# A change to a kernel

A Trainium2 kernel in raw Bass. Each change is traced through the code before it is run; then its result is given, and at the end why.

## The inputs

From the reference program:

~~~python
D_MODEL = 1024
BATCH = 1
SEQ = 256
DEPTH = 2
DEC_BATCH = 8
DEC_SEQ = 1
PAST_LEN = 2048
PAGE_SIZE = 128
RWKV_HEADS = 8
RWKV_HEAD_DIM = 64
RWKV_WIDTH = RWKV_HEADS * RWKV_HEAD_DIM
DECAY_LORA = 64
ICLR_LORA = 64
GATE_LORA = 128
GN_EPS = 64e-5
MLA_HEADS = 8
QK_NOPE_DIM = 64
QK_ROPE_DIM = 32
V_HEAD_DIM = 64
MLA_WIDTH = MLA_HEADS * V_HEAD_DIM
Q_LORA = 256
KV_LORA = 128
ROPE_THETA = 10000.0
MLA_SCALE = (QK_NOPE_DIM + QK_ROPE_DIM) ** -0.5
Q_BLOCK = 128
RWKV_PROJ = 3 * RWKV_WIDTH + DECAY_LORA + ICLR_LORA + GATE_LORA
MLA_PROJ = Q_LORA + KV_LORA + QK_ROPE_DIM
IN_PROJ = RWKV_PROJ + MLA_PROJ
MIX_WIDTH = RWKV_WIDTH + MLA_WIDTH
N_MEM = 256
MEM_HEADS = 4
MEM_HEAD_DIM = D_MODEL // MEM_HEADS
D_FF = 2816
RMS_EPS = 1e-6
kernel_name = 'hymba_rwkv7_mla_macaron_step'
~~~

The reference program's inputs, by name, type and shape:

~~~text
x_prompt: float32 [1, 256, 1024]
x_sample: float32 [8, 1, 1024]
cache_ckv: float32 [2, 160, 128, 128]
cache_krope: float32 [2, 160, 128, 32]
state_wkv: float32 [2, 8, 8, 64, 64]
state_shift: float32 [2, 8, 1792]
cache_mem_k: float32 [2, 8, 256, 4, 256]
cache_mem_v: float32 [2, 8, 256, 4, 256]
page_table: int32 [8, 16]
mem_prompt: float32 [1, 256, 1024]
norm_ffn1: float32 [2, 1024]
ffn1_w_gate: float32 [2, 1024, 2816]
ffn1_w_up: float32 [2, 1024, 2816]
ffn1_w_down: float32 [2, 2816, 1024]
norm_mix: float32 [2, 1024]
w_in: float32 [2, 1024, 2208]
shift_mu: float32 [2, 1792]
rwkv_w0: float32 [2, 512]
rwkv_w_up: float32 [2, 64, 512]
rwkv_a0: float32 [2, 512]
rwkv_a_up: float32 [2, 64, 512]
rwkv_g_up: float32 [2, 128, 512]
rwkv_k_k: float32 [2, 512]
rwkv_k_a: float32 [2, 512]
rwkv_r_k: float32 [2, 8, 64]
rwkv_gn_w: float32 [2, 512]
rwkv_gn_b: float32 [2, 512]
mla_q_norm: float32 [2, 256]
mla_w_uq: float32 [2, 256, 768]
mla_kv_norm: float32 [2, 128]
mla_w_uk: float32 [2, 128, 8, 64]
mla_w_uv: float32 [2, 128, 8, 64]
w_out: float32 [2, 1024, 1024]
norm_cross: float32 [2, 1024]
norm_mem: float32 [2, 1024]
mem_w_q: float32 [2, 1024, 1024]
mem_w_k: float32 [2, 1024, 1024]
mem_w_v: float32 [2, 1024, 1024]
mem_w_o: float32 [2, 1024, 1024]
norm_ffn2: float32 [2, 1024]
ffn2_w_gate: float32 [2, 1024, 2816]
ffn2_w_up: float32 [2, 1024, 2816]
ffn2_w_down: float32 [2, 2816, 1024]
norm_final: float32 [1024]
~~~

## The kernel

This version passes the check below. Parts that the changes do not touch are left out, as marked.

~~~python
from contextlib import ExitStack
import numpy as np
import concourse.bass as bass
from concourse import mybir
ALU = mybir.AluOpType
ACT = mybir.ActivationFunctionType
AX = mybir.AxisListType
F32 = mybir.dt.float32
I32 = mybir.dt.int32
P = 128
DEPTH, D, SEQ, NS = 2, 1024, 256, 8
NT = SEQ + NS
# ... lines 13 to 15 left out
H, HD = 8, 64
NJ = H // 2
RW = 14
NOPE, ROPE, CL = 64, 32, 128
QT = 2
PAST, PAGE = 2048, 128
JS = PAST // P
PER = 8
# ... lines 24 to 26 left out
MLA_SCALE = (NOPE + ROPE) ** -0.5
# ... lines 28 to 51 left out
class Signal:
    def __init__(self, name, sem, total, where, unit):
# ... lines 54 to 56 left out
    def by(self, instruction, times=1):
        instruction.then_inc(self.sem, self.unit)
        self.count[self.where["phase"]] += times
# ... lines 60 to 62 left out
    def at(self, k):
        phase = self.where["phase"]
        if phase == "before":
            return self.sem, self.unit * k
        if phase == "after":
            return self.sem, self.unit * (self.base + DEPTH * self.per + k)
        return self.sem, self.where["layer"] * (self.unit * self.per) + (k + self.base) * self.unit
# ... lines 70 to 72 left out
    def by(self, instruction):
        self.shared.by(instruction)
        self.place = self.shared.count["layer"]
    def at(self, k):
        return self.shared.at(self.place)
MILESTONES = {
    "tensor_milestones": "ckv_turned qs_ready snew_ready kk_norm sv_turned so_turned gn_mean bonus_ready gn_var "
                         "gate_up",
    "vector_milestones": "cq_ready ckv_ready kr_ready qs_out kk_raw logw_ready sv_ready state_ready so_ready so_out "
# ... lines 82 to 88 left out
        self.engine, self.done = engine, done
    def __call__(self, instruction, signal=None):
        signal = signal or self.done
# ... lines 92 to 94 left out
class Region:
    def __init__(self, tensor, start, end):
        self.tensor, self.at, self.end = tensor, start, end
    def take(self, *dims, parts=P):
        n = int(np.prod(dims))
        assert self.at + n <= self.end, (self.at, n, self.end)
        ap = self.tensor[0:parts, self.at:self.at + n]
        self.at += n
        if len(dims) > 1:
            names = "abcd"[:len(dims)]
            ap = ap.rearrange(f"p ({' '.join(names)}) -> p {' '.join(names)}",
                              **{x: d for x, d in zip(names[1:], dims[1:])})
        return ap
def build(nc, t, totals):
# ... lines 109 to 111 left out
    def signal(name):
        if name in MILESTONE_OF:
            if name not in milestones:
                milestones[name] = Milestone(signal(MILESTONE_OF[name]), totals.get(name, 1))
            return milestones[name]
        if name not in signals:
            unit = 16 if "loaded" in name or "spread" in name or name == "stored" else 1
            signals[name] = Signal(name, ctx.enter_context(nc.semaphore(name)), totals.get(name, (0, 0)), where, unit)
        return signals[name]
    def sbuf(name, shape, dtype=F32):
        return ctx.enter_context(nc.sbuf_tensor(name, shape, dtype))
    with ctx:
        ctx.enter_context(nc.allow_non_contiguous_dma("small strided pieces"))
        bank = [ctx.enter_context(nc.psum_tensor(f"bank{i}", [P, 512], F32)) for i in range(8)]
# ... lines 126 to 128 left out
        ones = sbuf("ones", [P, P])
# ... lines 130 to 136 left out
        shift0 = sbuf("shift0", [P, RW, NS])
# ... lines 138 to 140 left out
        ARENA = 25140
        arena = sbuf("arena", [P, ARENA])
# ... lines 143 to 155 left out
        ident = c("ident")
        r = Region(arena, 0, ARENA)
        hidden = r.take(KF, NT)
        silu = r.take(2, NT)
        r = Region(arena, 0, ARENA)
# ... lines 161 to 191 stand in the diff
        iclr = r.take(NJ, NT)
        kk = r.take(NJ, NT)
        AR = r.take(NJ, 2, P)
        Bt = r.take(NJ, P)
# ... lines 196 to 211 left out
        r = Region(arena, SOLVE, ARENA)
# ... lines 213 to 215 left out
        S = r.take(32, HD)
        St = r.take(32, HD)
        r = Region(arena, MIX + 4 * (NJ * NT), ARENA)
# ... lines 219 to 226 left out
        r = Region(arena, SOLVE, ARENA)
# ... lines 228 to 232 left out
        r = Region(arena, 0, ARENA)
# ... lines 234 to 239 left out
        m_prob_t = r.take(MH, 2, SEQ)
# ... lines 241 to 246 left out
        def mm(out, lhsT, rhs, start=True, stop=True):
            return nc.tensor.matmul(out, lhsT, rhs, start=start, stop=stop)
        def tp(out, in_, n=P):
            return nc.tensor.transpose(out, in_, ident[0:n, 0:n])
        kept = {}
        def wait_apart(engine, *waits):
            for s, value in waits:
                engine.wait_ge(s, value)
            if engine.engine in kept:
                engine.reg_alu(kept[engine.engine], kept[engine.engine], 16 * 3, ALU.bitwise_and)
# ... lines 257 to 298 left out
        def _(pool):
            chain = Chain(pool, signal("pool_step"))
            stored = signal("stored")
            where["phase"] = "before"
            signal("index_loaded").by(pool.dma_start(rows_idx[:], t["pages"]))
            signal("index_loaded").by(pool.dma_start(part_idx[:], t["page_part"]))
            ckv_rows = t["cache_ckv"].rearrange("l n (e t) c -> (l n e) (t c)", e=PER)
# ... lines 306 to 315 stand in the diff
                where["layer"] = layer
                wait_apart(pool, signal("mix_added").at(0),
                           signal("cross_added").at(0))
# ... lines 319 to 321 left out
                gather(0)
                gather(1)
                wait_apart(pool, signal("ckv_ready").at(1),
# ... lines 325 to 335 stand in the diff
                signal("state_loaded").by(
                    pool.dma_start(S, t["state_wkv"][layer].rearrange("b h (a v) k -> (b h a) v k", a=2)))
                wait_apart(pool, signal("sv_tok_ready").at(1))
# ... lines 339 to 341 left out
                for n in range(6):
                    src = vec_dram[n].rearrange("b (h k) -> (b h) k", h=H)
                    src = src.rearrange("p (o k) -> p o k", o=1).broadcast_to([NS * H, 2, HD])
# ... lines 345 to 355 left out
                for T in range(2):
                    for n in range(1, LEVELS):
# ... lines 358 to 361 left out
                        for g in range(2):
                            ins = nc.gpsimd.tensor_tensor(
                                Ml[:, 4 * g:4 * g + 4, :], MR_b[:, 4 * g:4 * g + 4, 0:P],
                                c("lvl", LEVELS)[:, n:n + 1, :].broadcast_to([P, 4, P]), ALU.mult)
# ... lines 366 to 399 left out
        def _(pe):
            def sum_squares(n, into=6):
                pe.wait_ge(*signal("sq_ready").at(n))
                for k in range(KD):
                    last = mm(bank[into][:, 0:NT], ones[:], sq[:, k, :], k == 0, k == KD - 1)
# ... lines 405 to 440 left out
            def mixing():
                pe.wait_ge(*signal("h_ready").at(2))
                for n in range(18):
# ... lines 444 to 446 left out
                    if n == 5:
                        pe.wait_ge(*signal("mla_sq_ready").at(2))
                        for k in range(QT):
                            last = mm(bank[4][:, 0:NT], ones[:], sq[:, k, :], k == 0, k == QT - 1)
                        signal("mla_sum_ready").by(last)
                        signal("mla_sum_ready").by(mm(bank[5][:, 0:NT], ones[:], sq[:, QT, :]))
# ... lines 453 to 468 left out
                for T in range(2):
                    last = tp(bank[6][:, T * P:T * P + P], ckv[:, T * P:T * P + P])
# ... lines 471 to 474 left out
                uk = sw("uk", j=NJ, n=CL)
                for h in range(H):
                    o0 = NOPE * (h % 2)
                    pe.wait_ge(*signal("q_out").at(min(NJ, h // 2 + 1) if h < 4 else NJ))
                    if h >= 4:
                        pe.wait_ge(*signal("qlat_out").at(h - 3))
                    signal("qlat_ready").by(mm(bank[h % 4][:, 0:NT], uk[o0:o0 + NOPE, h // 2, :],
                                               qn[o0:o0 + NOPE, h // 2, :]))
                pe.wait_ge(*signal("qr_ready").at(2))
                sel = c("sel", 4)
# ... lines 485 to 493 stand in the diff
                pe.wait_ge(*signal("olat_out").at(6))
                pe.wait_ge(*signal("sample_out").at(NS))
                for j in range(NJ):
                    for o0 in (0, 1):
                        h = 2 * j + o0
                        last = mm(bank[j][HD * o0:HD * o0 + HD, 0:NT], uv[:, h * HD:h * HD + HD], olat[:, h, :])
                    signal("omla_ready").by(last)
            def prompt_attention():
                units = [(0, 0, 4), (0, 4, 4)] + [(1, h, 2) for h in range(0, H, 2)]
                def scores(u):
                    qt, h0, nh = units[u]
                    if u >= 2:
                        pe.wait_ge(*signal("score_out").at(u - 1))
                    for i in range(nh):
                        h, n = h0 + i, (qt + 1) * P
                        out = bank[u % 2][:, i * n:i * n + n]
                        mm(out, qlat[:, h, qt * P:qt * P + P], ckv[:, 0:n], True, False)
                        last = mm(out, qr[:, h // 4, qt * P:qt * P + P], kr_group[:, h % 4, 0:n], False, True)
                    signal("score_ready").by(last)
                pe.wait_ge(*signal("qlat_out").at(H))
                scores(0)
                scores(1)
                for u, (qt, h0, nh) in enumerate(units):
                    pe.wait_ge(*signal("prob_ready").at(u + 1))
                    if u >= 2:
                        pe.wait_ge(*signal("prob_t_out").at(u - 1))
                    for i in range(4):
                        last = tp(bank[2 + u % 2][:, i * P:i * P + P], prob[:, u % 2, i * P:i * P + P])
                    signal("prob_t_ready").by(last)
                    if u + 2 < len(units):
                        scores(u + 2)
                    pe.wait_ge(*signal("prob_t_out").at(u + 1))
                    if u >= 2:
                        pe.wait_ge(*signal("olat_out").at(u - 1))
                    rhs = prob_t[:, u % 3, :]
                    if qt == 0:
                        last = mm(bank[4 + u % 2][:, 0:512], ckv_tok[:, 0, :], rhs)
                    else:
                        two = rhs.rearrange("p (h k q) -> p h k q", h=2, k=2)
                        for k in range(2):
# ... lines 534 to 585 stand in the diff
                pe.wait_ge(*signal("omla_out").at(NJ))
                for i in range(2):
                    for j in range(NJ):
                        last = mm(bank[4 * i + j][:, 0:NT], wa[64 * i:64 * i + 64, j * P:j * P + P],
# ... lines 590 to 597 left out
                for j in range(NJ):
                    last = tp(bank[4][0:6 * NS, j * P:j * P + P], sv[:, j, :, :].rearrange("p n b -> p (n b)"))
                signal("sv_turned").by(last)
                wait_apart(pe, signal("so_loaded").at(1))
                for j in range(NJ):
                    last = tp(bank[5][:, j * NS:j * NS + NS], so_tok[0:NS, j * P:j * P + P], NS)
# ... lines 604 to 631 left out
            def solve(T):
# ... lines 633 to 635 left out
                turned = [AR[:, :, 0, :], Bt, Kt, p[:, 8:12, T * P:T * P + P]]
                for n, src in enumerate(turned):
                    for j in range(NJ):
                        last = tp(bank[n][:, j * P:j * P + P], src[:, j, :])
# ... lines 640 to 737 left out
            def cross():
# ... lines 739 to 773 left out
                def scores(u):
                    qt, hp = units[u]
                    if u >= 2:
                        pe.wait_ge(*signal("m_less_max").at(u - 1))
                    for i in range(2):
                        for dt in range(2):
                            k = 2 * (2 * hp + i) + dt
                            last = mm(bank[4 + u % 2][:, i * NM:i * NM + NM], q[:, k, qt * P:qt * P + P], KT[:, k, :],
                                      dt == 0, dt == 1)
                    signal("m_score_ready").by(last)
# ... lines 784 to 811 left out
                for b in range(NS):
# ... lines 813 to 817 left out
                    for h in range(MH):
                        out = bank[6 + b // 2 % 2][32 * h:32 * h + 32, (b % 2) * MD:(b % 2) * MD + MD]
                        for mt in range(2):
                            last = mm(out, m_pt[:, b, mt, h:h + 1].broadcast_to([P, 32]),
                                      v_b[:, mt, h * MD:h * MD + MD], mt == 0, mt == 1)
                    signal("mem_v_used").by(last)
                for n in range(4):
                    pe.wait_ge(*signal("ms_outputs").at(n + 1))
                    for i in range(4):
                        b, dt = 2 * n + i // 2, i % 2
                        last = tp(bank[2 + n][:, i * P:i * P + P], m_rows[:, b, dt * P:dt * P + P])
# ... lines 829 to 856 left out
        def _(act):
            chain = Chain(act, signal("act_step"))
            def run(out, in_, func=ACT.Copy, done=None, **more):
                chain(nc.scalar.activation(out, in_, func, **more), signal(done) if done else None)
# ... lines 861 to 875 left out
            def mixing():
                dest = [cq[:, 0, :], cq[:, 1, :], ckv, kr_raw]
                for n in range(18):
# ... lines 879 to 882 left out
                    if n == 3:
                        run(sq[:, 0:QT, :].rearrange("p a b -> p (a b)"), cq.rearrange("p a b -> p (a b)"),
                            ACT.Square, "mla_sq_ready")
                        run(sq[:, QT, :], ckv, ACT.Square, "mla_sq_ready")
# ... lines 887 to 892 left out
                for h in range(H):
                    act.wait_ge(*signal("qlat_ready").at(h + 1))
                    run(qlat[:, h, :], bank[h % 4][:, 0:NT], done="qlat_out")
                units = [(0, 0, 4), (0, 4, 4)] + [(1, h, 2) for h in range(0, H, 2)]
                def exponentials(u):
                    act.wait_ge(*signal("score_less_max").at(u + 1))
                    run(prob[:, u % 2, :], prob[:, u % 2, :], ACT.Exp, "exp_ready", scale=MLA_SCALE)
                exponentials(0)
                for u, (qt, h0, nh) in enumerate(units):
                    if u + 1 < len(units):
                        exponentials(u + 1)
                    act.wait_ge(*signal("prob_t_ready").at(u + 1))
                    run(prob_t[:, u % 3, :], bank[2 + u % 2][:, 0:512], done="prob_t_out")
                    act.wait_ge(*signal("olat_ready").at(u + 1))
# ... lines 907 to 928 stand in the diff
            def rwkv():
                act.wait_ge(*signal("sample_out").at(NS))
                act.wait_ge(*signal("stored").at(3))
# ... lines 932 to 934 left out
                for j in range(NJ):
                    run(w1[:, j, :], bank[j][:, 0:NT], ACT.Sigmoid, bias=v("w0", j),
                        done="wa_out" if j == NJ - 1 else None)
                act.wait_ge(*signal("wa_ready").at(2))
                for j in range(NJ):
                    run(iclr[:, j, :], bank[4 + j][:, 0:NT], ACT.Sigmoid, bias=v("a0", j),
# ... lines 941 to 944 left out
                run(sv[:, :, 1, :], logw[:, :, SEQ:NT], ACT.Exp, "sv_decay")
# ... lines 946 to 948 left out
                for T in range(2):
                    act.wait_ge(*signal("decays").at(T + 1))
                    ts = slice(T * P, T * P + P)
                    run(dex, dex, ACT.Exp)
                    run(din, cum[:, :, ts], ACT.Exp)
                    run(dinv, cum[:, :, ts], ACT.Exp, "decays_ready", scale=-1.0)
                    for n in range(4):
                        act.wait_ge(*signal("tok_turned").at(4 * T + n + 1))
                        run(tok[:, n, :], bank[n][:, 0:512], done="tok_out", scale=-1.0 if n == 1 else 1.0)
# ... lines 958 to 983 left out
            def cross():
# ... lines 985 to 999 left out
                def exponentials(u):
                    act.wait_ge(*signal("m_less_max").at(u + 1))
                    run(m_prob[:, u, :], m_prob[:, u, :], ACT.Exp, "m_exp_ready", scale=MEM_SCALE)
# ... lines 1003 to 1011 left out
                run(m_rows.rearrange("p b m -> p (b m)"), m_rows.rearrange("p b m -> p (b m)"), ACT.Exp,
                    "ms_exp_ready", scale=MEM_SCALE)
                for k in range(KD):
                    act.wait_ge(*signal("mo_ready").at(k + 1))
                    run(o[:, k, 0:SEQ], bank[k % 2][:, 0:SEQ], done="mo_out")
# ... lines 1017 to 1055 left out
        def _(dve):
            chain = Chain(dve, signal("dve_step"))
            def out_of(done):
                return signal(done) if done else None
            def tt(out, a, b, op, done=None):
                chain(nc.vector.tensor_tensor(out, a, b, op), out_of(done))
            def ts(out, a, s1, op0, s2=None, op1=None, done=None):
                if op1 is None:
                    chain(nc.vector.tensor_scalar(out, a, s1, None, op0), out_of(done))
                else:
                    chain(nc.vector.tensor_scalar(out, a, s1, s2, op0, op1), out_of(done))
            def stt(out, a, s, b, op0, op1, done=None):
                chain(nc.vector.scalar_tensor_tensor(out=out, in0=a, scalar=s, in1=b, op0=op0, op1=op1), out_of(done))
            def copy(out, a, done=None):
                chain(nc.vector.tensor_copy(out, a), out_of(done))
            def largest(out, a, done=None):
                chain(nc.vector.tensor_reduce(out, a, AX.X, ALU.max), out_of(done))
            def total(out, a, done=None):
                chain(nc.vector.tensor_reduce(out, a, AX.X, ALU.add), out_of(done))
            def clear(out, done=None):
                chain(nc.vector.memset(out, 0.0), out_of(done))
            def over(ap, *shape):
                return ap.rearrange("p (o n) -> p o n", o=1).broadcast_to(list(shape))
            def last_dim(ap, *shape):
                return ap.rearrange("p (n o) -> p n o", o=1).broadcast_to(list(shape))
            def flat(ap):
                return ap.rearrange("p a b -> p (a b)")
            def root_of_inverse(ap):
                k = signal("inverse_ready").count[where["phase"]] + 1
                chain(nc.vector.reciprocal(ap, ap), signal("inverse_ready"))
                dve.wait_ge(*signal("root_ready").at(k))
            def inverse_rms(out, sums, n, eps):
                ts(out, sums, 1.0 / n, ALU.mult, eps, ALU.add)
# ... lines 1089 to 1095 left out
            def ffn(f):
# ... lines 1097 to 1105 left out
                with dve.Fori(0, KD // 2) as i:
                    for u in range(2):
                        at = f * (KD // 2) + i
                        dve.wait_ge(*signal(f"down_used{u}").at(at + 1))
                        signal(f"ffn_added{u}").by(
                            nc.vector.scalar_tensor_tensor(out=xT[:, 2 * i + u, :], in0=bank[4 + u][:, 0:NT],
                                                           scalar=0.5, in1=xT[:, 2 * i + u, :], op0=ALU.mult,
                                                           op1=ALU.add), KD // 2)
                for u in range(2):
                    dve.wait_ge(*signal(f"ffn_added{u}").at((f + 1) * (KD // 2)))
            def mixing():
# ... lines 1117 to 1119 left out
                clear(qr_group.rearrange("p a b c -> p (a b c)"))
# ... lines 1121 to 1126 left out
                inverse_rms(rstd[:], bank[5][:, 0:NT], CL, RMS_EPS)
                stt(ckv, ckv, v("kv_norm"), rstd[:], ALU.mult, ALU.mult, "ckv_ready")
                dve.wait_ge(*signal("rot_ready").at(1))
                tt(kr, kr_raw, c("cos"), ALU.mult)
                tt(diff, bank[6][:, 0:NT], c("sin"), ALU.mult)
                tt(kr, kr, diff, ALU.add, "kr_ready")
                for g in range(4):
                    copy(kr_group[32 * g:32 * g + 32, g, :], kr[32 * g:32 * g + 32, 0:SEQ])
                dve.wait_ge(*signal("small_loaded").at(2))
                for n, j in enumerate([12, 13] + list(range(12))):
                    dve.wait_ge(*signal("proj_out").at(5 + n))
                    src = ptmp[:, n % 2, :]
                    tt(diff[:, 0:SEQ], src[:, 0:SEQ], src[:, 1:SEQ + 1], ALU.subtract)
                    tt(diff[:, SEQ:NT], shift0[:, j, :], src[:, SEQ + 1:NT + 1], ALU.subtract)
                    stt(p[:, j, :], diff, v("mu", j), src[:, 1:NT + 1], ALU.mult, ALU.add)
                    copy(shift_out[:, j, :], src[:, SEQ:NT + 1], "shifted")
                dve.wait_ge(*signal("ckv_turned").at(1))
                copy(ckv_tok.rearrange("p a b -> p (a b)"), bank[6][:, 0:256])
                for g in range(2):
                    dve.wait_ge(*signal("rot_ready").at(g + 2))
                    tt(qr[:, g, :], qr_raw[:, g, :], c("cos"), ALU.mult)
                    tt(diff, bank[4 + g][:, 0:NT], c("sin"), ALU.mult)
                    tt(qr[:, g, :], qr[:, g, :], diff, ALU.add, "qr_ready")
                dve.wait_ge(*signal("qs_ready").at(1))
                for g in range(4):
# ... lines 1152 to 1165 stand in the diff
                    n = (qt + 1) * P
                    pr = prob[:, u % 2, :].rearrange("p (h k) -> p h k", h=nh)
                    ps = bank[u % 2][:, 0:512].rearrange("p (h k) -> p h k", h=nh)
                    dve.wait_ge(*signal("score_ready").at(u + 1))
                    if u >= 2:
                        dve.wait_ge(*signal("prob_t_ready").at(u - 1))
                    if qt:
                        copy(pr[:, :, 0:P], ps[:, :, 0:P])
                    tt(pr[:, :, n - P:n], ps[:, :, n - P:n], over(c("causal"), P, nh, P), ALU.add, "score_out")
                    largest(stat[:, 8, 0:nh], pr)
                    tt(pr, pr, last_dim(stat[:, 8, 0:nh], P, nh, n), ALU.subtract, "score_less_max")
                less_max(0)
                for u in range(len(units)):
# ... lines 1179 to 1181 left out
                    n = (qt + 1) * P
                    pr = prob[:, u % 2, :].rearrange("p (h k) -> p h k", h=nh)
                    dve.wait_ge(*signal("exp_ready").at(u + 1))
# ... lines 1185 to 1221 stand in the diff
                dve.wait_ge(*signal("stored").at(3))
                for j in range(NJ):
                    ts(kk[:, j, :], kc[:, j, :], v("k_k", j), ALU.mult, done="kk_raw" if j == NJ - 1 else None)
                dve.wait_ge(*signal("wa_out").at(1))
                ts(flat(logw), flat(w1), -DECAY_C, ALU.mult, done="logw_ready")
                for j in range(NJ):
                    chain(nc.vector.tensor_tensor_scan(cum[:, j, :], c("keep"), logw[:, j, 0:SEQ], 0.0, ALU.mult,
                                                       ALU.add))
                dve.wait_ge(*signal("kk_norm").at(1))
                for j in range(NJ):
                    ts(w1[:, j, :], bank[j][:, 0:NT], 1e-24, ALU.max)
# ... lines 1233 to 1235 left out
                for j in range(NJ):
                    ts(w1[:, j, :], iclr[:, j, :], -1.0, ALU.add, v("k_a", j), ALU.mult)
                stt(flat(kc), flat(w1), 1.0, flat(kc), ALU.add, ALU.mult)
                tt(flat(iclr), flat(iclr), flat(kk), ALU.mult)
                for n, src in ((0, rr), (2, kc), (3, kk), (4, iclr), (5, vv)):
                    copy(sv[:, :, n, :], src[:, :, SEQ:NT])
                dve.wait_ge(*signal("sv_decay").at(1))
                copy(sv[:, :, 0, :], rr[:, :, SEQ:NT], "sv_ready")
# ... lines 1244 to 1246 left out
                def by_key(n):
                    return over(svb[:, n, :], *full)
                tt(St, S, by_key(3), ALU.mult)
                total(skk, St)
                tt(S, S, by_key(1), ALU.mult)
                tt(St, last_dim(skk, *full), by_key(4), ALU.mult)
                tt(S, S, St, ALU.subtract)
                tt(St, last_dim(svv, *full), by_key(2), ALU.mult)
                tt(S, S, St, ALU.add, "state_ready")
                tt(St, S, by_key(0), ALU.mult)
                total(so, St, "so_ready")
                dve.wait_ge(*signal("so_turned").at(1))
                copy(oT[:, :, SEQ:NT], bank[5][:, 0:NJ * NS].rearrange("p (a b) -> p a b", a=NJ), "so_out")
                dve.wait_ge(*signal("stored").at(4))
                clear(Z[:, 0, :], "z_cleared")
                for T in range(2):
# ... lines 1263 to 1265 left out
                    tt(dex, cum[:, :, cols], logw[:, :, cols], ALU.subtract, "decays")
# ... lines 1267 to 1271 left out
                    for i in range(4):
                        dve.wait_ge(*signal("pairs_ready").at(10 * T + i + 1))
                        tt(MR_b[:, 2 * i:2 * i + 2, :], bank[4 + i][:, 0:512].rearrange("p (h n) -> p h n", h=2),
                           over(c("mb"), P, 2, 2 * P), ALU.mult, "mb_out")
                    for i in range(4):
                        dve.wait_ge(*signal("pairs_ready").at(10 * T + i + 5))
                        tt(MR_k[:, 2 * i:2 * i + 2, :], bank[i][:, 0:512].rearrange("p (h n) -> p h n", h=2),
                           over(c("mk"), P, 2, 2 * P), ALU.mult, "mk_out")
                    four = [P, 4, P]
                    for g in range(2):
                        hs = slice(4 * g, 4 * g + 4)
                        dve.wait_ge(*signal("pairs_ready").at(10 * T + g + 9))
                        tt(X[:, hs, :], bank[4 + g][:, 0:512].rearrange("p (h n) -> p h n", h=4),
                           over(c("neg0"), *four), ALU.mult)
                        tt(X[:, hs, :], X[:, hs, :], over(ident, *four), ALU.add)
                        tt(XT[:, hs, :], MR_b[:, hs, 0:P], over(c("lvl")[:, 0:P], *four), ALU.mult)
                        tt(XT[:, hs, :], XT[:, hs, :], over(ident, *four), ALU.add, "x_out")
                    for n in range(1, LEVELS):
                        for g in range(2):
                            hs = slice(4 * g, 4 * g + 4)
                            dve.wait_ge(*signal("xy_ready").at(2 * (T * (LEVELS - 1) + n - 1) + g + 1))
                            if n < LEVELS - 1:
                                tt(flat(X[:, hs, :]), flat(X[:, hs, :]), bank[2 + g][:, 0:512], ALU.subtract)
                            tt(flat(XT[:, hs, :]), flat(XT[:, hs, :]), bank[4 + g][:, 0:512], ALU.subtract, "x_out")
                    dve.wait_ge(*signal("y0_out").at(T + 1))
                    for cc in range(2):
                        n, o0 = 2 * T + cc, CHUNK * cc
                        tt(dcm, over(c("blk"), P, NJ, P),
                           din[:, :, o0 + CHUNK - 1:o0 + CHUNK].broadcast_to([P, NJ, P]), ALU.mult)
                        dve.wait_ge(*signal("u_ready").at(n + 1))
                        tt(U[o0:o0 + CHUNK, :], bank[0][o0:o0 + CHUNK, 0:512], Y0[o0:o0 + CHUNK, :], ALU.add, "u_out")
                        dve.wait_ge(*signal("z_ready").at(n + 1))
                        tt(Z[:, (n + 1) % 3, :], Z[:, n % 3, :], bank[1][:, 0:512], ALU.add)
# ... lines 1305 to 1307 left out
                for j in range(NJ):
                    ts(e1[:, j, :], e1[:, j, :], v("r_k", j), ALU.mult, done="rkr_ready" if j == NJ - 1 else None)
                dve.wait_ge(*signal("gn_mean").at(1))
                for j in range(NJ):
                    stt(oT[:, j, :], bank[j][:, 0:NT], -1.0 / HD, oT[:, j, :], ALU.mult, ALU.add,
# ... lines 1313 to 1393 left out
        at, n = CON[name]
# ... lines 1395 to 1419 left out
def kernel(**inputs):
# ... lines 1421 to 1478 left out
    ckv, kr = got["o_ckv"].transpose(0, 2, 1), got["o_krope"].transpose(0, 2, 1)
# ... lines 1480 to 1488 left out
~~~

## The check

Each version is built for the chip and then run in the instruction-level simulator with its race detector on. The run must end, and the outputs must be finite and agree with the reference within bounds. A version can fail by a data race, a semaphore race, a deadlock, NaN or inf, wrong values, a read of memory that it has not written, or a refusal by the build. The simulator fills memory that was never written with NaN and refuses most reads of bytes that still belong to an earlier tile. The race detector takes semaphore waits and drains, with what follows from them, as order. Queue order serves between TensorE's matmuls and transposes, except in the row-tile case below; on another engine it does not order a compute instruction's write after an earlier compute instruction's read, whatever the distance. It also counts as data races, when nothing orders them, two engines on one PSUM bank and 32-partition quadrant, reads included; two matmuls from different row tiles of one tiling mode into one bank and quadrant; and two Pool instructions in which different Q7 cores both read or both write the same 16 partitions, the cores being counted from each operand's start partition. A wait on an engine's compute instruction covers its earlier compute instructions. Most reads of SBUF or PSUM bytes last written under another tensor's name are refused, padding included.

## Change 1, to the kernel above

~~~diff
--- before.py
+++ after.py
@@ -161,31 +161,42 @@
         p = r.take(RW, NT)
         MIX = r.at
         r = Region(arena, MIX, ARENA)
+        rows1 = r.at
         ptmp = r.take(2, NT + 1)
         diff = r.take(NT)
-        shift_out = r.take(RW, NS + 1)
         cq = r.take(QT, NT)
-        ckv = r.take(NT)
         kr_raw = r.take(NT)
-        kr = r.take(NT)
+        qr = r.take(2, NT)
+        past2 = r.at
         kr_group = r.take(4, SEQ)
         qn = r.take(NJ, NT)
         qr_raw = r.take(2, NT)
-        qr = r.take(2, NT)
+        rows0 = r.at
+        prob = r.take(2, 512)
+        prob_t = r.take(3, 512)
+        shift_out = r.take(RW, NS + 1)
+        ckv = r.take(NT)
+        kr = r.take(NT)
         qr_group = r.take(4, H, NS)
         qlat = r.take(H, NT)
         olat = r.take(H, NT)
         ckv_tok = r.take(2, CL)
-        prob = r.take(2, 512)
-        prob_t = r.take(3, 512)
+        stat = r.take(10, H)
         ckv_t = r.take(JS, P)
-        kr_t = r.take(4, P)
-        s_sc = r.take(JS, H)
-        s_pr = r.take(JS, H)
-        stat = r.take(12, 64)
-        s_new = r.take(H, NS)
-        past_ckv = r.take(2, JS * CL)
-        past_kr = r.take(2, JS * ROPE)
+        kr_t = r.take(2, 4 * P)
+        s_max = r.take(NS, 5)
+        s_stat = r.take(4, NS)
+        past_ckv = [r.take(JS * CL), r.take(JS * CL)]
+        past_kr = [r.take(JS * ROPE), r.take(JS * ROPE)]
+        r = Region(arena, past2, rows0)
+        past_ckv.append(r.take(JS * CL))
+        past_kr.append(r.take(JS * ROPE))
+        r = Region(arena, rows0, rows0 + 5 * 512)
+        s_rows = [r.take(PAST)]
+        s_pt = r.take(JS, H)
+        s_o = r.take(2, CL)
+        r = Region(arena, rows1, past2)
+        s_rows.append(r.take(PAST))
         r = Region(arena, MIX, ARENA)
         logw = r.take(NJ, NT)
         cum = r.take(NJ, SEQ)
@@ -306,10 +317,8 @@
             kr_rows = t["cache_krope"].rearrange("l n (e t) c -> (l n e) (t c)", e=PER)
             def gather(b):
                 at = bass.IndirectOffsetOnAxis(ap=rows_idx[:, b:b + 1], axis=0)
-                signal(f"past_loaded{b % 2}").by(
-                    pool.indirect_dma_start(past_ckv[:, b % 2, :], None, ckv_rows, at))
-                signal(f"past_loaded{b % 2}").by(
-                    pool.indirect_dma_start(past_kr[:, b % 2, :], None, kr_rows, at))
+                signal(f"past_loaded{b % 3}").by(pool.indirect_dma_start(past_ckv[b % 3], None, ckv_rows, at))
+                signal(f"past_loaded{b % 3}").by(pool.indirect_dma_start(past_kr[b % 3], None, kr_rows, at))
             where["phase"] = "layer"
             keep_register(pool)
             with pool.Fori(0, DEPTH) as layer:
@@ -325,11 +334,13 @@
                            signal("kr_ready").at(1))
                 stored.by(pool.dma_start(t["o_ckv"][layer], ckv))
                 stored.by(pool.dma_start(t["o_krope"][layer], kr[0:ROPE, :]))
-                for b in range(2, NS):
-                    wait_apart(pool, signal("pv_ready").at(b - 1))
-                    gather(b)
                 wait_apart(pool, signal("shifted").at(RW))
                 stored.by(pool.dma_start(t["o_shift"][layer], shift_out))
+                wait_apart(pool, signal("olat_out").at(6))
+                gather(2)
+                for b in range(3, NS):
+                    wait_apart(pool, signal("pv_ready").at(b - 2))
+                    gather(b)
                 wait_apart(pool, stored.at(3))
                 wait_apart(pool, signal("omla_out").at(NJ),
                            signal("sample_out").at(NS))
@@ -485,9 +496,6 @@
                 for h in range(H):
                     last = mm(bank[7][:, h * NS:h * NS + NS], sel[:, h % 4, :], qr[:, h // 4, SEQ:NT])
                 signal("qs_ready").by(last)
-                pe.wait_ge(*signal("snew_products").at(2))
-                mm(bank[6][:, 0:64], ones[:], stat[:, 0, :], True, False)
-                signal("snew_ready").by(mm(bank[6][:, 0:64], ones[:], stat[:, 1, :], False, True))
                 prompt_attention()
                 sample_attention()
                 uv = sw("uv")
@@ -534,52 +542,72 @@
                             last = mm(bank[4 + u % 2][:, 0:256], ckv_tok[:, k, :], two[:, :, k, :], k == 0, k == 1)
                     signal("olat_ready").by(last)
             def sample_attention():
-                def turn(b):
-                    pe.wait_ge(*signal(f"past_loaded{b % 2}").at(2 * (b // 2) + 2))
-                    if b == 0:
-                        pe.wait_ge(*signal("prob_t_out").at(6))
-                        pe.wait_ge(*signal("olat_out").at(6))
-                    else:
-                        pe.wait_ge(*signal("past_t_dve").at(2 * b))
-                        pe.wait_ge(*signal("past_t_act").at(3 * b))
-                    for n in range(4):
+                def turn(m):
+                    b, n = m // 4, m % 4
+                    if n == 0:
+                        pe.wait_ge(*signal(f"past_loaded{b % 3}").at(2 * (b // 3) + 2))
+                    if m >= 3:
+                        pe.wait_ge(*signal("ckv_t_out").at(m - 2))
+                    if n == 0:
+                        if b:
+                            pe.wait_ge(*signal("kr_t_out").at(b))
                         for i in range(4):
-                            j = 4 * n + i
-                            last = tp(bank[n][:, i * P:i * P + P], past_ckv[:, b % 2, j * CL:j * CL + CL])
-                        signal("turned").by(last)
+                            last = tp(bank[7][:, i * P:i * P + P], past_kr[b % 3][:, i * P:i * P + P])
+                        signal("kr_turned").by(last)
                     for i in range(4):
-                        last = tp(bank[4][:, i * P:i * P + P], past_kr[:, b % 2, i * P:i * P + P])
+                        j = 4 * n + i
+                        last = tp(bank[m % 3][:, i * P:i * P + P], past_ckv[b % 3][:, j * CL:j * CL + CL])
                     signal("turned").by(last)
-                def scores(b):
-                    pe.wait_ge(*signal("past_t_dve").at(2 * b + 2))
-                    pe.wait_ge(*signal("past_t_act").at(3 * b + 3))
+                def scores(m):
+                    b, n = m // 4, m % 4
+                    pe.wait_ge(*signal("ckv_t_out").at(m + 1))
+                    if n == 0:
+                        pe.wait_ge(*signal("kr_t_out").at(b + 1))
+                    if m >= 2:
+                        pe.wait_ge(*signal("s_rows_out").at(m - 1))
+                    out = bank[4 + m % 2]
+                    mm(out[0:H, 0:512], qlat[:, :, SEQ + b], ckv_t[:, 4 * n:4 * n + 4, :], True, False)
+                    for g in range(4):
+                        last = mm(out[0:H, g * P:g * P + P], qr_group[:, g, :, b], kr_t[:, b % 2, n * P:n * P + P], False, g == 3)
+                    signal("s_ready").by(last)
+                def turn_probabilities(b):
+                    wait_apart(pe, signal("s_exp_ready").at(b + 1))
                     if b:
-                        pe.wait_ge(*signal("s_out").at(b))
+                        wait_apart(pe, signal("pt_out").at(b))
                     for j in range(JS):
-                        out = bank[5][:, j * H:j * H + H]
-                        mm(out, ckv_t[:, j, :], qlat[:, :, SEQ + b], True, False)
-                        last = mm(out, kr_t[:, j // 4, :], qr_group[:, j % 4, :, b], False, True)
-                    signal("s_ready").by(last)
-                pe.wait_ge(*signal("qs_out").at(1))
-                turn(0)
-                scores(0)
-                for b in range(NS):
-                    if b + 1 < NS:
-                        turn(b + 1)
-                    pe.wait_ge(*signal("smax_rows").at(b + 1))
+                        last = tp(bank[3][:, j * H:j * H + H], s_rows[b % 2][0:H, j * P:j * P + P], H)
+                    signal("pt_ready").by(last)
+                def values(b):
+                    pe.wait_ge(*signal("pt_out").at(b + 1))
                     if b:
                         pe.wait_ge(*signal("sample_out").at(b))
-                    signal("smax_turned").by(tp(bank[6][0:H, 0:P], stat[:, 2, 0:H]))
-                    pe.wait_ge(*signal("smax_diag").at(b + 1))
-                    signal("smax_all").by(mm(bank[6][:, P:P + H], ones[0:H, :], stat[0:H, 4, 0:H]))
-                    if b + 1 < NS:
-                        scores(b + 1)
-                    pe.wait_ge(*signal("ssum_rows").at(b + 1))
-                    signal("ssum_ready").by(mm(bank[6][:, 256:256 + H], ones[:], stat[:, 5, 0:H]))
+                    mm(bank[6][0:H, P:2 * P], ckv[:, SEQ + b:SEQ + b + 1].broadcast_to([P, H]), ident)
                     for j in range(JS):
-                        last = mm(bank[7][:, 0:H], past_ckv[:, b % 2, j * CL:j * CL + CL], s_pr[:, j, :],
+                        last = mm(bank[6][0:H, 0:P], s_pt[:, j, :], past_ckv[b % 3][:, j * CL:j * CL + CL],
                                   j == 0, j == JS - 1)
                     signal("pv_ready").by(last)
+                def turn_outputs(b):
+                    wait_apart(pe, signal("o_rows").at(b + 1))
+                    if b:
+                        wait_apart(pe, signal("sample_out").at(b))
+                    signal("o_turned").by(tp(bank[6][:, 256:256 + H], s_o[0:H, b % 2, :], H))
+                pe.wait_ge(*signal("qs_out").at(1))
+                pe.wait_ge(*signal("prob_t_out").at(6))
+                pe.wait_ge(*signal("olat_out").at(6))
+                for b in range(NS):
+                    out = bank[6][0:H, 272 + b:273 + b]
+                    mm(out, qlat[:, :, SEQ + b], ckv[:, SEQ + b:SEQ + b + 1], True, False)
+                    last = mm(out, qr_group[:, 0, :, b], kr[:, SEQ + b:SEQ + b + 1], False, True)
+                signal("snew_ready").by(last)
+                for m in range(4 * NS + 6):
+                    if m < 4 * NS:
+                        turn(m)
+                    if 0 <= m - 2 < 4 * NS:
+                        scores(m - 2)
+                    if m >= 7:
+                        stage, b = (turn_probabilities, values, turn_outputs, None)[(m - 7) % 4], (m - 7) // 4
+                        if stage and b < NS:
+                            stage(b)
             def rwkv():
                 wa = sw("wa_up")
                 pe.wait_ge(*signal("lora_ready").at(2))
@@ -907,22 +935,31 @@
                     n = nh * P
                     run(olat[:, h0:h0 + nh, qt * P:qt * P + P],
                         bank[4 + u % 2][:, 0:n].rearrange("p (h q) -> p h q", h=nh), done="olat_out")
-                def turned(b):
-                    act.wait_ge(*signal("turned").at(5 * b + 5))
-                    if b:
-                        act.wait_ge(*signal("s_ready").at(b))
-                    for n in (2, 3):
-                        run(ckv_t[:, 4 * n:4 * n + 4, :].rearrange("p a b -> p (a b)"), bank[n][:, 0:512],
-                            done="past_t_act")
-                    run(kr_t.rearrange("p a b -> p (a b)"), bank[4][:, 0:512], done="past_t_act")
-                turned(0)
-                for b in range(NS):
-                    if b + 1 < NS:
-                        turned(b + 1)
-                    act.wait_ge(*signal("s_less_max").at(b + 1))
-                    run(stat[:, 7, 0:H], stat[:, 7, 0:H], ACT.Exp, scale=MLA_SCALE)
-                    run(s_pr.rearrange("p a b -> p (a b)"), s_sc.rearrange("p a b -> p (a b)"), ACT.Exp,
-                        "s_exp_ready", scale=MLA_SCALE)
+                for m in range(4 * NS + 6):
+                    if m < 4 * NS and m % 4 == 0:
+                        act.wait_ge(*signal("kr_turned").at(m // 4 + 1))
+                        if m >= 8:
+                            act.wait_ge(*signal("s_ready").at(m - 4))
+                        run(kr_t[:, m // 4 % 2, :], bank[7][:, 0:512], done="kr_t_out")
+                    if 0 <= m - 2 < 4 * NS:
+                        b, n = (m - 2) // 4, (m - 2) % 4
+                        act.wait_ge(*signal("s_ready").at(m - 1))
+                        if n == 0 and b >= 2:
+                            act.wait_ge(*signal("pt_ready").at(b - 1))
+                            act.wait_ge(*signal("s_sum_ready").at(b - 1))
+                        run(s_rows[b % 2][0:H, n * 512:n * 512 + 512], bank[4 + m % 2][0:H, 0:512], done="s_rows_out")
+                        if n == 3:
+                            act.wait_ge(*signal("s_bias_ready").at(b + 1))
+                            bias = s_stat[0:H, 0, b:b + 1]
+                            run(s_stat[0:H, 1, b:b + 1], s_max[0:H, b, 4:5], ACT.Exp, scale=MLA_SCALE, bias=bias)
+                            run(s_rows[b % 2][0:H, :], s_rows[b % 2][0:H, :], ACT.Exp, "s_exp_ready", scale=MLA_SCALE,
+                                bias=bias)
+                    if m >= 7 and (m - 7) % 4 == 0:
+                        b = (m - 7) // 4
+                        act.wait_ge(*signal("pt_ready").at(b + 1))
+                        if b:
+                            act.wait_ge(*signal("pv_ready").at(b))
+                        run(s_pt.rearrange("p a b -> p (a b)"), bank[3][:, 0:P], done="pt_out")
                 for j in range(NJ):
                     act.wait_ge(*signal("omla_ready").at(j + 1))
                     run(mixT[:, NJ + j, :], bank[j][:, 0:NT], done="omla_out")
@@ -1152,14 +1189,6 @@
                     rows = slice(32 * g, 32 * g + 32)
                     copy(qr_group[rows, g, :, :], bank[7][rows, 0:64].rearrange("p (h b) -> p h b", h=H),
                          "qs_out" if g == 3 else None)
-                dve.wait_ge(*signal("qlat_out").at(H))
-                three = [P, H, NS]
-                tt(stat[:, 0, :].rearrange("p (h b) -> p h b", h=H), qlat[:, :, SEQ:NT], over(ckv[:, SEQ:NT], *three),
-                   ALU.mult, "snew_products")
-                tt(stat[:, 1, :].rearrange("p (h b) -> p h b", h=H), qr_group[:, 0, :, :], over(kr[:, SEQ:NT], *three),
-                   ALU.mult, "snew_products")
-                dve.wait_ge(*signal("snew_ready").at(1))
-                copy(s_new.rearrange("p a b -> p (a b)"), bank[6][:, 0:64])
                 units = [(0, 0, 4), (0, 4, 4)] + [(1, h, 2) for h in range(0, H, 2)]
                 def less_max(u):
                     qt, _, nh = units[u]
@@ -1185,37 +1214,42 @@
                     total(stat[:, 9, 0:nh], pr)
                     chain(nc.vector.reciprocal(stat[:, 9, 0:nh], stat[:, 9, 0:nh]))
                     tt(pr, pr, last_dim(stat[:, 9, 0:nh], P, nh, n), ALU.mult, "prob_ready")
-                def turned(b):
-                    dve.wait_ge(*signal("turned").at(5 * b + 2))
-                    if b:
-                        dve.wait_ge(*signal("s_ready").at(b))
-                    for n in (0, 1):
-                        copy(ckv_t[:, 4 * n:4 * n + 4, :].rearrange("p a b -> p (a b)"), bank[n][:, 0:512],
-                             "past_t_dve")
-                by_head = s_sc.rearrange("p j h -> p h j")
-                turned(0)
-                for b in range(NS):
-                    dve.wait_ge(*signal("s_ready").at(b + 1))
-                    copy(s_sc.rearrange("p a b -> p (a b)"), bank[5][:, 0:JS * H], "s_out")
-                    largest(stat[:, 2, 0:H], by_head)
-                    tt(stat[:, 2, 0:H], stat[:, 2, 0:H], s_new[:, :, b], ALU.max, "smax_rows")
-                    if b + 1 < NS:
-                        turned(b + 1)
-                    dve.wait_ge(*signal("smax_turned").at(b + 1))
-                    largest(stat[0:H, 3, 0:1], bank[6][0:H, 0:P])
-                    ts(stat[0:H, 4, 0:H], ident[0:H, 0:H], stat[0:H, 3, 0:1], ALU.mult, done="smax_diag")
-                    dve.wait_ge(*signal("smax_all").at(b + 1))
-                    tt(stat[:, 7, 0:H], s_new[:, :, b], bank[6][:, P:P + H], ALU.subtract)
-                    tt(s_sc, s_sc, over(bank[6][:, P:P + H], P, JS, H), ALU.subtract, "s_less_max")
-                    dve.wait_ge(*signal("s_exp_ready").at(b + 1))
-                    total(stat[:, 5, 0:H], s_pr.rearrange("p j h -> p h j"), "ssum_rows")
-                    ts(stat[:, 8, 0:H], stat[:, 7, 0:H], ckv[:, SEQ + b:SEQ + b + 1], ALU.mult)
-                    dve.wait_ge(*signal("ssum_ready").at(b + 1))
-                    tt(stat[:, 6, 0:H], stat[:, 7, 0:H], bank[6][:, 256:256 + H], ALU.add)
-                    chain(nc.vector.reciprocal(stat[:, 6, 0:H], stat[:, 6, 0:H]))
-                    dve.wait_ge(*signal("pv_ready").at(b + 1))
-                    tt(stat[:, 8, 0:H], stat[:, 8, 0:H], bank[7][:, 0:H], ALU.add)
-                    tt(olat[:, :, SEQ + b], stat[:, 8, 0:H], stat[:, 6, 0:H], ALU.mult, "sample_out")
+                dve.wait_ge(*signal("snew_ready").at(1))
+                copy(s_max[0:H, :, 4], bank[6][0:H, 272:280])
+                for m in range(4 * NS + 6):
+                    if m < 4 * NS:
+                        dve.wait_ge(*signal("turned").at(m + 1))
+                        if m >= 4:
+                            dve.wait_ge(*signal("s_ready").at(m - 3))
+                        n = m % 4
+                        copy(ckv_t[:, 4 * n:4 * n + 4, :].rearrange("p a b -> p (a b)"), bank[m % 3][:, 0:512],
+                             "ckv_t_out")
+                    if 0 <= m - 2 < 4 * NS:
+                        b, n = (m - 2) // 4, (m - 2) % 4
+                        dve.wait_ge(*signal("s_rows_out").at(m - 1))
+                        largest(s_max[0:H, b, n:n + 1], s_rows[b % 2][0:H, n * 512:n * 512 + 512])
+                        if n == 3:
+                            largest(s_stat[0:H, 0, b:b + 1], s_max[0:H, b, :])
+                            ts(s_stat[0:H, 0, b:b + 1], s_stat[0:H, 0, b:b + 1], -MLA_SCALE, ALU.mult,
+                               done="s_bias_ready")
+                    if m < 6:
+                        continue
+                    b = (m - 6) // 4
+                    if (m - 6) % 4 == 0:
+                        dve.wait_ge(*signal("s_exp_ready").at(b + 1))
+                        total(s_stat[0:H, 2, b:b + 1], s_rows[b % 2][0:H, :], "s_sum_ready")
+                        tt(s_stat[0:H, 2, b:b + 1], s_stat[0:H, 2, b:b + 1], s_stat[0:H, 1, b:b + 1], ALU.add)
+                        chain(nc.vector.reciprocal(s_stat[0:H, 2, b:b + 1], s_stat[0:H, 2, b:b + 1]))
+                    if (m - 6) % 4 == 2:
+                        dve.wait_ge(*signal("pv_ready").at(b + 1))
+                        if b >= 2:
+                            dve.wait_ge(*signal("o_turned").at(b - 1))
+                        ts(s_o[0:H, b % 2, :], bank[6][0:H, P:2 * P], s_stat[0:H, 1, b:b + 1], ALU.mult)
+                        tt(s_o[0:H, b % 2, :], s_o[0:H, b % 2, :], bank[6][0:H, 0:P], ALU.add)
+                        ts(s_o[0:H, b % 2, :], s_o[0:H, b % 2, :], s_stat[0:H, 2, b:b + 1], ALU.mult, done="o_rows")
+                    if (m - 6) % 4 == 3:
+                        dve.wait_ge(*signal("o_turned").at(b + 1))
+                        copy(olat[:, :, SEQ + b], bank[6][:, 256:256 + H], "sample_out")
             def rwkv():
                 rr, kc, vv = p[:, 0:NJ, :], p[:, NJ:2 * NJ, :], p[:, 2 * NJ:3 * NJ, :]
                 dve.wait_ge(*signal("omla_out").at(NJ))
~~~

### Trace

**1. Hunks in order.**
- - Arena map: `rows1`, `past2`, `rows0` marks; `shift_out`, `ckv`, `kr`, `prob`, `prob_t`, `qr` move; `stat` shrinks to `(10, H)`; `kr_t` doubles; `past_ckv`/`past_kr` become three slots; `s_max`, `s_stat` are new; new `s_rows`, `s_pt`, `s_o` overlay older buffers.
- Pool `gather`: `b % 3`, semaphores `past_loaded0..2`.
- Pool loop: shift store moves ahead; gather(2) waits `olat_out`; later ones wait `pv_ready` at b-2.
- PE: the old snew matmuls go.
- PE `sample_attention`: banks 0-2 ckv turns, 3 probabilities, 4/5 scores, 6 new-token scores, values and outputs, 7 kr turns.
- ACT: `kr_t`, `s_rows`, exponentials, `s_pt`.
- DVE: snew products go; `ckv_t` copies, maxima, sums, output rows, `olat`.

**2. Space.** `p` takes 14*264 = 3696, so MIX = 3696 = `rows1`. `ptmp` ends at 4226, `diff` 4490, `cq` 5018, `kr_raw` 5282, `qr` 5810 = `past2`. `kr_group` ends at 6834, `qn` 7890, `qr_raw` 8418 = `rows0`. `prob` ends at 9442, `prob_t` 10978, `shift_out` 11104, `ckv` 11368, `kr` 11632, `qr_group` 11888, `qlat` 14000, `olat` 16112, `ckv_tok` 16368, `stat` 16448, `ckv_t` 18496, `kr_t` 19520, `s_max` 19560, `s_stat` 19592, past slots 23688 and 24712. ARENA is 25140, so 428 floats (1712 bytes) remain.
Sub-regions: past slot 2 needs 2560 of 2608; rows0 needs 2048+128+256 = 2432 of 2560; `s_rows[1]` needs 2048 of 2114. Every `take` assertion holds.

**3. Does an overlay write land on live data?** `s_rows[1]` covers 3696..5744: `ptmp`, `diff`, `cq`, `kr_raw`, part of `qr`. ACT writes it only after `olat_ready` at 6, and PE's last read of `qr` (the prompt scores) precedes that signal. DVE's reads precede `prob_ready`, which PE waited for. `s_rows[0]` and `s_pt` sit on `prob`/`prob_t`; the same `olat_ready` wait covers their PE readers. `s_o` is first written after `pv_ready` at 1, later still. `shift_out` starts at 10978, exactly where rows0's limit ends, so its pending store is untouched.

**4. Slot 2.** gather(2) overwrites `kr_group`, `qn`, `qr_raw`. It waits `signal("olat_out").at(6)`; there are 6 units, so this is the last, and PE's scores and q products came before. DVE's `qr_raw` reads precede `qr_ready`, for which PE waited. Ordered.

**5. Slot reuse and semaphores.** gather(3) waits `pv_ready` at 1, which is values(0), the last reader of slot 0; gather(7) waits at 5, values(4), slot 1. PE waits `2 * (b // 3) + 2`: b=0 gives 2, b=5 gives 4, b=7 gives 6. Each is the full count of both DMAs of every round issued so far, and the next round on a slot starts only after PE passed the wait. No partial count can satisfy it. The names contain "loaded", so the unit is 16.

**6. PSUM banks 0-2, 7, 4/5.** turn(m) writes bank m%3 after `ckv_t_out` at m-2, the copy of m-3. First use follows `prob_t_out` and `olat_out` at 6. Bank 7 waits `kr_t_out` at b; before that, `qs_out`. scores(m) waits `s_rows_out` at m-1, the evacuation of m-2, same bank. ACT at iteration m reads index m-2, whose parity matches `4 + m % 2`. Two engines never meet there.

**7. Bank 6.** Could values(0) overwrite or collide with DVE's `copy(s_max[0:H, :, 4], bank[6][0:H, 272:280])`? values(0) waits `pt_out` 1, which needs `pt_ready` 1, then `s_exp_ready` 1, then `s_bias_ready` 1, which DVE raises after that copy. Then values(b) waits `sample_out` at b, and `turn_outputs` waits `o_rows` at b+1 after DVE's row reads. The chain closes at each turn.
The `start` of the pv group clears only bits, as the Trainium skill's PSUM page says, so the token copy in columns 128..255 keeps its data. Each snew group finishes before the next starts, so their clears are harmless too.

**8. Arithmetic of scores.** `kr_t[:, b % 2, n*P:...]` has partition 32g+c for token group j = 4n+g, and `qr_group` g is nonzero only on rows 32g..32g+31. Column block g of chunk n is j = 4n+g in `ckv_t[:, 4n:4n+4]`. These agree. The g matmuls use `start=False` after a full 512-column start, so the bits are set and they add. `stop` only at g=3 has no hardware effect by the PSUM page.
Softmax: bias = -scale*max over five columns including the new token; sum plus the new token's weight; output (ckv·w + pv)/sum. The token row comes from broadcast `ckv` against `ident`, giving `ckv[c]` in every head row. Transposition keys j and partition p match `past_ckv` chunks.

**9. SBUF reuse.** `ckv_t` chunk at m waits `s_ready` at m-3 = scores(m-4). `kr_t` at m=8 waits `s_ready` 4, scores(3), the last of b=0. `s_rows` for b=2 waits `pt_ready` 1 and `s_sum_ready` 1. `s_pt` waits `pv_ready` at b. `s_o` at b=2 waits `o_turned` 1. In-place Exp follows `s_bias_ready`, after DVE's maxima. All closed.

**10. Deadlock, by iteration.** m=0: PE turns, ACT and DVE copy. m=2: scores(0) needs `ckv_t_out` 1, made at DVE 0. m=5: ACT evacuates index 3, DVE takes the maximum, ACT exponentiates. m=6: DVE sums b=0. m=7: PE turns probabilities, ACT copies. m=8: values(0), DVE rows. m=9: outputs(0), `sample_out` 1. m=12: turn needs gather(3), which needs pv at m=8. PE iteration 4b+8 needs DVE only through iteration 4b+6 before values(b), and values' `sample_out` comes from DVE 4b+5. The end: 37-7=30, remainder 2, b=7, outputs(7); DVE 37-6=31, remainder 3, `sample_out` 8. No cycle appears.

**11. Removed waits and operands.** DVE's `qlat_out` wait served the removed products; PE still waits `qlat_out` before the prompt scores. `stat` rows 8 and 9 with up to 4 columns fit `(10, 8)`. The VectorE instructions use at most one PSUM tensor; `ts` takes a `[8,1]` scalar; the Activation bias is `[8,1]`. Transposes of 8 rows use `ident[0:8,0:8]`. After the loop PE waits `sample_out` at NS before banks 0-3 are rewritten.
RWKV overlays: ACT waits `sample_out` and `stored` 3, DVE `omla_out` and `stored` 3, so moved `olat` and `shift_out` are safe. Gathers 0 and 1 now start at 19592 instead of 20016; the Pool waits for `cross_added` and `mix_added` precede them. The hidden lines there are not judged.

**12. Weighing.** No fault is found in the printed lines. The riskiest new access is the PE write of bank 6 in values(0) against DVE's snew copy, closed by `wait_apart(pe, signal("s_exp_ready").at(b + 1))` through `s_bias_ready`; next is gather(2) over `kr_group`, closed by `signal("olat_out").at(6)`. The forecast is a pass, with remaining doubt in the left-out lines.

Verdict before the run: it passes the check (chance of passing: 80 in 100).

### Result

The version passed the check.

## Why change 1 passed

A near version failed with a data race:

~~~text
PsumBankConflict: PSUM bank conflict (core 0): Activation READ(bank7) and the earlier PE WRITE(bank7) both use PSUM bank 7, partitions 0-31, and nothing orders them: the earlier instruction is PE instruction #817 and engine Activation is only synchronized with PE instructions through #811.
Prior Instruction I-1392 :  PE Matmult out=[dt.float32@bank7_set+256:[[512, 128], [1, 128]]] in=[dt.float32@con_set:[[3216, 128], [1, 128]], dt.float32@arena_set+23432:[[25140, 128], [1, 128]]] start_tensor_calc=True stop_tensor_calc=True is_transpose=True tile_size=(128, 128) tile_position=(0, 0) 
[cut]
~~~

From that version to this one (the hunks that bear on the fault; 4 others are left out):

~~~diff
--- before.py
+++ after.py
@@ -549,7 +549,10 @@
                     if m >= 3:
                         pe.wait_ge(*signal("ckv_t_out").at(m - 2))
-                    if m >= 4:
-                        pe.wait_ge(*signal("kr_t_out").at(m - 3))
-                    tp(bank[7][:, n * P:n * P + P], past_kr[b % 3][:, n * P:n * P + P])
+                    if n == 0:
+                        if b:
+                            pe.wait_ge(*signal("kr_t_out").at(b))
+                        for i in range(4):
+                            last = tp(bank[7][:, i * P:i * P + P], past_kr[b % 3][:, i * P:i * P + P])
+                        signal("kr_turned").by(last)
                     for i in range(4):
                         j = 4 * n + i
@@ -934,9 +937,9 @@
                         bank[4 + u % 2][:, 0:n].rearrange("p (h q) -> p h q", h=nh), done="olat_out")
                 for m in range(4 * NS + 6):
-                    if m < 4 * NS:
-                        act.wait_ge(*signal("turned").at(m + 1))
-                        if m >= 4:
-                            act.wait_ge(*signal("s_ready").at(m - 3))
-                        run(kr_t[:, m % 4, :], bank[7][:, (m % 4) * P:(m % 4) * P + P], done="kr_t_out")
+                    if m < 4 * NS and m % 4 == 0:
+                        act.wait_ge(*signal("kr_turned").at(m // 4 + 1))
+                        if m >= 8:
+                            act.wait_ge(*signal("s_ready").at(m - 4))
+                        run(kr_t[:, m // 4 % 2, :], bank[7][:, 0:512], done="kr_t_out")
                     if 0 <= m - 2 < 4 * NS:
                         b, n = (m - 2) // 4, (m - 2) % 4
~~~

The place most easily broken is bank 7, where PE turns the rope keys and ACT copies them out. The deciding rule is in the message and in the Trainium skill's PSUM page: two engines on one bank and 32-partition quadrant must be ordered, even at disjoint columns.

The near version turned one 128-column chunk per `turn(m)`. For bank 7, `turn(m)` itself waited only `signal("kr_t_out").at(m - 3)`, and only from `m >= 4`, which protects the reuse of the same columns. Nothing held `turn(m + 1)` back while ACT copied chunk m from other columns of the bank. The message shows this: PE #817, a transpose, writes `bank7_set+256`, the third chunk, while ACT is synchronized with PE only through #811. The ACT read is likely the copy of the first chunk, after `turned` at 1: `turn(1)` issues five transposes, #812 to #816, so #811 is the last of `turn(0)`; the part of the message shown does not give the read's columns.

The passing version fills the whole bank with four transposes, raises `signal("kr_turned").by(last)`, and ACT copies `bank[7][:, 0:512]` once after `signal("kr_turned").at(m // 4 + 1)`. PE writes it again only after `signal("kr_t_out").at(b)`. Writing and reading therefore alternate: sample 1's transposes wait for count 1, sample 7's for count 7.

On a chip. No chip run of this version is shown, and a pass in the simulator leaves that open.

The trace in hindsight. The forecast was right. Step 6 decided it: "Bank 7 waits `kr_t_out` at b; before that, `qs_out`" is the wait that separates PE's next transposes from ACT's copy. The step did not quote the other half, `kr_turned`, which keeps the copy behind all four transposes. Step 12 ranked bank 6 and gather(2) as riskiest and did not name bank 7.

The recounted arena end 24712, the 428 floats left and the last trip at m = 37 all agree.

Step 11 left the gathers' start, now 19592, to hidden lines; the pass settles that doubt for the simulator only.

To carry over. When a change lets PE fill a PSUM bank in pieces while another engine copies earlier pieces out, check that each write waits for every unfinished read of that bank and quadrant, since a wait per column range is not enough.
